# A change to a kernel

A Trainium2 kernel in raw Bass. Each change is traced through the code before it is run; then its result is given, and at the end why.

## The inputs

From the reference program:

~~~python
D_MODEL = 1024
BATCH = 1
SEQ = 256
DEPTH = 2
N_ATTN = (DEPTH + 1) // 2
N_LRU = DEPTH // 2
N_DENSE = (DEPTH + 1) // 2
N_MOE = DEPTH // 2
N_HEADS = 8
HEAD_DIM = D_MODEL // N_HEADS // 2
V_DIM = 2 * HEAD_DIM
Q_BLOCK = 128
SCALE = HEAD_DIM ** -0.5
NEG_INF = -1e30
NUM_BUCKETS = 32
MAX_EXACT = NUM_BUCKETS // 2
MAX_DISTANCE = 128
D_RNN = 1280
N_LRU_BLOCKS = 10
LRU_BLOCK = D_RNN // N_LRU_BLOCKS
CONV_WIDTH = 4
LRU_C = 8.0
D_FF = 2816
N_EXPERTS = 8
TOP_K = 2
D_FF_EXPERT = 3584
NORM_EPS = 1e-6
SUBLN_EPS = 1e-5
kernel_name = "hybrid_diffattn_rglru_moe"
~~~

The reference program's inputs, by name, type and shape:

~~~text
x: float32 [1, 256, 1024]
norm_mix: float32 [2, 1024]
norm_ffn: float32 [2, 1024]
norm_final: float32 [1024]
rel_bias: float32 [32, 8]
attn_w_qkv: float32 [1, 1024, 3072]
attn_w_o: float32 [1, 1024, 1024]
attn_lambda_q1: float32 [1, 64]
attn_lambda_k1: float32 [1, 64]
attn_lambda_q2: float32 [1, 64]
attn_lambda_k2: float32 [1, 64]
attn_subln: float32 [1, 128]
lru_w_in: float32 [1, 1024, 2560]
lru_conv_w: float32 [1, 4, 1280]
lru_conv_b: float32 [1, 1280]
lru_gate_a_w: float32 [1, 10, 128, 128]
lru_gate_a_b: float32 [1, 1280]
lru_gate_x_w: float32 [1, 10, 128, 128]
lru_gate_x_b: float32 [1, 1280]
lru_lambda: float32 [1, 1280]
lru_w_out: float32 [1, 1280, 1024]
ffn_w_gate: float32 [1, 1024, 2816]
ffn_w_up: float32 [1, 1024, 2816]
ffn_w_down: float32 [1, 2816, 1024]
moe_router: float32 [1, 1024, 8]
moe_w_gate: float32 [1, 8, 1024, 3584]
moe_w_up: float32 [1, 8, 1024, 3584]
moe_w_down: float32 [1, 8, 3584, 1024]
~~~

## The kernel

This version passes the check below. Parts that the changes do not touch are left out, as marked.

~~~python
import math
from contextlib import ExitStack
import numpy as np
import concourse.bass as bass
from concourse import mybir
F32 = mybir.dt.float32
F32R = mybir.dt.float32r
BF16 = mybir.dt.bfloat16
I32 = mybir.dt.int32
ALU = mybir.AluOpType
ACT = mybir.ActivationFunctionType
AX_X = mybir.AxisListType.X
P = 128
# ... lines 14 to 19 left out
def build_trunk(nc, x, norm_mix, norm_ffn, norm_final, rel_bias, w_qkv, w_o, lq1, lk1, lq2, lk2, subln,
                w_in, conv_w, conv_b, ga_w, ga_b, gx_w, gx_b, lam_p, w_out,
                f_gate, f_up, f_down, router, m_gate, m_up, m_down, out):
    _, S, D = x.shape
    NB = S // P
    KC = D // P
    HEADS = rel_bias.shape[1]
    BUCKETS = rel_bias.shape[0]
    HD = lq1.shape[1]
    VD = 2 * HD
    SCALE = HD ** -0.5
    LAM_INIT = 0.8 - 0.6 * math.exp(0.0)
    R = w_out.shape[1]
    RB = R // P
    FF = f_gate.shape[2]
    E = m_gate.shape[1]
# ... lines 36 to 39 left out
    XP = 3
# ... lines 41 to 44 left out
    def cols4(w, half, c0):
        return w.rearrange("(c p) n -> p c n", p=P)[:, 4 * half:4 * half + 4, c0:c0 + 512]
    def cols8(w, c0):
        return w.rearrange("(c p) n -> p c n", p=P)[:, :, c0:c0 + 256]
    def rows2(w, r0):
        return w[r0:r0 + 256, :].rearrange("(s p) n -> p s n", p=P)
# ... lines 51 to 59 stand in the diff
    fg, fu, fd = f_gate[0], f_up[0], f_down[0]
# ... lines 61 to 73 left out
    P_IN = len(static)
# ... lines 75 to 109 left out
    rel_scratch = nc.dram_tensor("rel_scratch", [HEADS, 3 * P], F32).ap()
    with ExitStack() as ctx:
        def sb(name, shape, dt=F32):
            return ctx.enter_context(nc.sbuf_tensor(name, shape, dt))
        def sem(name):
            return ctx.enter_context(nc.semaphore(name))
# ... lines 116 to 118 left out
        xres = sb("xres", [P, NB, D])
        hn = sb("hn", [P, NB, D])
# ... lines 121 to 124 left out
        work = sb("work", [P, 10760])
        ident = sb("ident", [P, P])
        iota_s = sb("iota_s", [P, P])
# ... lines 128 to 134 stand in the diff
        nt = small[:, 6:8]
        lam_e = small[:, 10:12]
        ntmp = small[:, 12:14]
# ... lines 138 to 141 left out
        gab = prm[:, 5 * RB:6 * RB]
# ... lines 143 to 148 stand in the diff
        er = small[:, 176:184].rearrange("p (h k) -> p h k", h=2)
        oss = small[:, 184:248].rearrange("p (k n) -> p k n", k=4)
# ... lines 151 to 153 left out
        combs = small[:, 276:276 + NB * (E + XP + 2)].rearrange("p (b n) -> p b n", b=NB)
# ... lines 155 to 157 left out
        counts = small[:, 328:336]
# ... lines 159 to 166 left out
        subln_b = work[:, 10496:10624]
        lamv = work[:, 9728:9984].rearrange("p (k n) -> p k n", k=4)
        rows_in = work[:, 9984:10112]
        rel_in = work[:, 10112:10120]
# ... lines 171 to 173 left out
        rel_row = work[0:HEADS, 8192:8192 + 3 * P]
        flip = work[:, 10240:10368]
        bias_up = work[:, 4096:6144]
        act_f = work[:, 0:1024].rearrange("p (b n) -> p b n", b=NB)
        aT_hi = split[:, 0:1024].rearrange("p (s t) -> p s t", s=4)
# ... lines 179 to 185 stand in the diff
        xb = work[:, 10240:10240 + 2 * 259].rearrange("p (n t) -> p n t", n=2)
# ... lines 187 to 193 stand in the diff
        xtf = work[:, 704:2752].rearrange("p (c t) -> p c t", c=KC)
        rt_b = [work[:, 512 + 16 * k:528 + 16 * k].rearrange("p (b e) -> p b e", b=NB) for k in range(12)]
# ... lines 196 to 207 left out
        sel16 = sb("sel16", [P, NB, E], BF16)
        ps = ctx.enter_context(nc.psum_tensor("ps", [P, 8, 512], F32))
# ... lines 210 to 216 stand in the diff
        x_ready, sq_ready, var_ready, root_ready, hn_ready = (sem("x_ready"), sem("sq_ready"), sem("var_ready"),
                                                              sem("root_ready"), sem("hn_ready"))
        xt_ps, xt_hi_ok, xt_lo_ok = sem("xt_ps"), sem("xt_hi_ok"), sem("xt_lo_ok")
        prm_ps, prm_ok, rel_ps, rel_row_ok = sem("prm_ps"), sem("prm_ok"), sem("rel_ps"), sem("rel_row_ok")
        flip_ps, bias_ok = sem("flip_ps"), sem("bias_ok")
        lam_dot, lam_exp, decay_exp, decay_in = sem("lam_dot"), sem("lam_exp"), sem("decay_exp"), sem("decay_in")
        q_out, k_out, v_out_a, v_out_d = sem("q_out"), sem("k_out"), sem("v_out_a"), sem("v_out_d")
        s_done, masked, exp_done, probs = sem("s_done"), sem("masked"), sem("exp_done"), sem("probs")
        t_done, aT_ok, o_done, o_out = sem("t_done"), sem("aT_ok"), sem("o_done"), sem("o_out")
        ovar, oroot, on_ready = sem("ovar"), sem("oroot"), sem("on_ready")
        fs, fa, ft, fh, fl = sem("f_silu"), sem("f_act"), sem("f_tr"), sem("f_hi"), sem("f_lo")
# ... lines 228 to 233 stand in the diff
                                                          sem("pos_ps"), sem("route_ok"))
        dl_ok, de_ok, h_hi_ok, h_lo_ok = sem("dl_ok"), sem("de_ok"), sem("h_hi_ok"), sem("h_lo_ok")
        oh_ok, oht_ps, oht_ok = sem("oh_ok"), sem("oht_ps"), sem("oht_ok")
        gat_ps, gat_hi, gat_lo = sem("gat_ps"), sem("gat_hi"), sem("gat_lo")
        es_ok, ea_ok, et_ps, eh_ok, el_ok = sem("es_ok"), sem("ea_ok"), sem("et_ps"), sem("eh_ok"), sem("el_ok")
        ys_hi, ys_lo, sc_ps, sc_ok, out_done = sem("ys_hi"), sem("ys_lo"), sem("sc_ps"), sem("sc_ok"), sem("out_done")
# ... lines 240 to 246 stand in the diff
                    sp.wait_ge(lo_ready, uses * PASS + (n - land_back(n) + 1))
                dst = land(n)[:, 0:src.shape[1] * src.shape[2]]
# ... lines 249 to 259 stand in the diff
                    sp.dma_start(gain[:, :], norm_ffn[0:1, :].to_broadcast([P, D])).then_inc(in_gain, 16)
                if n == P_IN - 3:
                    sp.wait_ge(hn_ready, 4)
                    sp.dma_start(gain[:, :], norm_mix[1:2, :].to_broadcast([P, D])).then_inc(in_gain, 16)
                    sp.dma_start(wga, ga_w[0].rearrange("n d e -> d n e")).then_inc(in_lru, 16)
# ... lines 265 to 283 left out
            for b in range(NB):
                sp.wait_ge(hn_ready, 9 + b)
                sp.dma_start(out[0, b * P:(b + 1) * P, :], hn[:, b, :]).then_inc(out_done, 16)
            sp.wait_ge(out_done, 16 * NB)
# ... lines 288 to 300 stand in the diff
            nc.gpsimd.iota(iota_s[:, :], pattern=[[1, P]], base=0, channel_multiplier=0,
# ... lines 302 to 305 left out
        def _(act):
            links = [0]
            done = [0]
            def copy(out, in_):
                return nc.scalar.activation(out, in_, ACT.Copy)
            def hi_upto(n):
                while done[0] <= min(n, P_MOE - 1):
                    k = done[0]
                    act.wait_ge(landed[land_slot(k)], 16 * landings(k))
                    if k >= half_back(k):
                        act.wait_ge(piece_used, k - half_back(k) + 1)
                    copy(w_hi[:, half_slot(k), :], land(k)).then_inc(hi_ready, 1)
# ... lines 318 to 327 stand in the diff
                act.wait_ge(var_ready, t + 1)
                nc.scalar.activation(sd, nt, ACT.Sqrt).then_inc(root_ready, 1)
            def xt_split(count, banks, c0):
                for j, b in enumerate(banks):
                    act.wait_ge(xt_ps, count + j + 1)
                    copy(xt_hi[:, c0 + 2 * j:c0 + 2 * j + 2, :],
                         ps[:, b, :].rearrange("p (c t) -> p c t", c=2)).then_inc(xt_hi_ok, 1)
            def exps(h):
                act.wait_ge(masked, 4 * (h + 1))
                for c in range(2):
                    for b in range(2):
                        seg = ex[:, h % 2, c, 256 * (1 - b):256 + 128 * (1 - b)]
                        k = 2 * c + b
                        nc.scalar.activation(seg, seg, ACT.Exp, bias=mx[:, h % 2, k:k + 1], scale=-1.0,
                                             accum_out=es[:, h % 2, k:k + 1]).then_inc(exp_done, 1)
            def aT_out(h):
                act.wait_ge(t_done, h + 1)
                if h >= 2:
                    act.wait_ge(o_done, h - 1)
                copy(aT[:, h % 2, :], ps[:, 2, 0:384]).then_inc(aT_ok, 1)
            def o_evac(h):
                act.wait_ge(o_done, h + 1)
                copy(hn[:, :, P * h:P * h + P],
                     ps[:, 3, 0:256].rearrange("p (b n) -> p b n", b=NB)).then_inc(o_out, 1)
            def q_evac(n, k):
                act.wait_ge(piece_used, n + 1)
                copy(qT[:, 2 * k:2 * k + 2, :], ps[:, 0, :].rearrange("p (h t) -> p h t", h=2)).then_inc(q_out, 1)
            def v_evac(n, part):
                act.wait_ge(piece_used, n + 1)
                copy(v[:, 0, 512 * part:512 * part + 512], ps[:, 0, :]).then_inc(v_out_a, 1)
            def head_root(k):
# ... lines 359 to 422 stand in the diff
            nc.scalar.activation(lt[:, 1, :], lt[:, 0, :], ACT.Exp, scale=-1.0).then_inc(de_ok, 1)
            hi_upto(P_FFN + 2)
# ... lines 425 to 446 left out
            hi_upto(P_IN + 2)
# ... lines 448 to 464 stand in the diff
                                         bias=gxb[:, b:b + 1]).then_inc(ri_ok, 1)
                    nc.scalar.activation(rg[:, m, :], ps[:, 2, 256 * m:256 * m + 256], ACT.Sigmoid,
                                         bias=gab[:, b:b + 1]).then_inc(act_link, 1)
                    links[0] += 1
                act.wait_ge(act_link, links[0])
                for m in range(2):
# ... lines 471 to 478 stand in the diff
                                     ACT.Gelu_apprx_tanh).then_inc(gelu_ok, 1)
                hi_upto(P_IN + RB // 2 + j + 3)
            for j in range(RB // 2):
                act.wait_ge(y_ok, j + 1)
                copy(yT_hi[:, 2 * j:2 * j + 2, :], gate[:, 2 * j:2 * j + 2, :]).then_inc(yh_ok, 1)
# ... lines 484 to 545 left out
        def _(dve):
            links = [0]
            done = [0]
            V = nc.vector
            def link(ins):
                links[0] += 1
                ins.then_inc(dve_link, 1)
                dve.wait_ge(dve_link, links[0])
            def lo_upto(n):
                while done[0] <= min(n, P_MOE - 1):
                    k = done[0]
                    dve.wait_ge(hi_ready, k + 1)
                    V.tensor_tensor(w_lo[:, half_slot(k), :], land(k), w_hi[:, half_slot(k), :].bitcast(F32),
                                    ALU.subtract).then_inc(lo_ready, 1)
                    done[0] += 1
            def rsqrt(out, var, root_of, tmp, step=link):
# ... lines 562 to 564 left out
                step(V.tensor_scalar(tmp, tmp, -0.5, 1.5, ALU.mult, ALU.add))
# ... lines 566 to 573 stand in the diff
                for b in range(NB):
                    V.scalar_tensor_tensor(hn[:, b, :], xres[:, b, :], rstd[:, b:b + 1], gain[:, :],
                                           ALU.mult, ALU.mult).then_inc(hn_ready, 1)
            def xt_split(count, banks, c0):
                for j, b in enumerate(banks):
                    dve.wait_ge(xt_hi_ok, count + j + 1)
                    V.tensor_tensor(xt_lo[:, c0 + 2 * j:c0 + 2 * j + 2, :], ps[:, b, :].rearrange("p (c t) -> p c t", c=2),
                                    xt_hi[:, c0 + 2 * j:c0 + 2 * j + 2, :].bitcast(F32),
                                    ALU.subtract).then_inc(xt_lo_ok, 1)
            def mask(h):
# ... lines 584 to 588 left out
                for c in range(2):
                    for b in range(2):
                        n0, n1 = 256 * (1 - b), 256 + 128 * (1 - b)
# ... lines 592 to 605 left out
            def k_evac(n, k):
                dve.wait_ge(piece_used, n + 1)
                V.tensor_copy(kT[:, 2 * k:2 * k + 2, :], ps[:, 1, :].rearrange("p (h t) -> p h t", h=2)).then_inc(k_out, 1)
            def v_evac(n, part):
                dve.wait_ge(piece_used, n + 1)
                V.tensor_copy(v[:, 1, 512 * part:512 * part + 512], ps[:, 1, :]).then_inc(v_out_d, 1)
            def head_norm(k):
# ... lines 613 to 627 left out
            def add_to_x(banks):
                for k, bank in enumerate(banks):
# ... lines 630 to 637 stand in the diff
            V.memset(rel_row[:, S:3 * P], NEG / SCALE)
            for k in range(BUCKETS):
# ... lines 640 to 701 stand in the diff
            dve.wait_ge(de_ok, 1)
            link(V.tensor_scalar(lt[:, 2, :], lt[:, 1, :], 2.0, None, ALU.add))
# ... lines 704 to 707 left out
            for k in range(15, 1, -2):
                link(V.scalar_tensor_tensor(lt[:, 3, :], lt[:, 3, :], 1.0 / k, lt[:, 2, :], ALU.add, ALU.mult))
            link(V.scalar_tensor_tensor(lt[:, 3, :], lt[:, 3, :], 1.0, lt[:, 1, :], ALU.add, ALU.mult))
# ... lines 711 to 716 stand in the diff
            norm(1)
            xt_split(8, range(4), 0)
# ... lines 719 to 746 left out
            def times(j):
                dve.wait_ge(ri_ok, 2 * j + 2)
                V.tensor_tensor(ix[:, 2 * j:2 * j + 2, :], ig, xc[:, j % 2], ALU.mult).then_inc(ix_ok, 1)
            for j in range(RB // 2):
                lo_upto(P_IN + j + 2)
                dve.wait_ge(xb_ok, j + 1)
                if j >= 2:
                    dve.wait_ge(ri_ps, j - 1)
                for m in range(2):
                    b = 2 * j + m
                    V.tensor_scalar(xc[:, j % 2, m, :], xb[:, m, 3:3 + S], cvw[:, 3, b:b + 1], cvb[:, b:b + 1],
                                    ALU.mult, ALU.add).then_inc(dve_link, 1)
                links[0] += 2
                dve.wait_ge(dve_link, links[0])
                for tap in range(3):
# ... lines 762 to 770 left out
                    if tap < 2:
                        dve.wait_ge(dve_link, links[0])
                if j:
                    times(j - 1)
# ... lines 775 to 796 stand in the diff
                dve.wait_ge(gelu_ok, j + 1)
                V.tensor_tensor(pair, pair, hs[:, 2 * j:2 * j + 2, :], ALU.mult).then_inc(y_ok, 1)
# ... lines 799 to 817 left out
            def bc(a):
                return a.to_broadcast([P, NB, E])
            def over_blocks(a):
                return a.unsqueeze(1).to_broadcast([P, NB, E])
            lg, eq, oh1, oh2, comb, sel, tmp = rt_b[0], rt_b[1], rt_b[2], rt_b[3], rt_b[4], rt_b[5], rt_b[6]
            m1, m2, mi = rt_b[7][:, :, 0:1], rt_b[7][:, :, 1:2], rt_b[7][:, :, 2:3]
            diff, e2, g1, g2 = (rt_b[8][:, :, k:k + 1] for k in range(4))
# ... lines 825 to 835 left out
            link(V.scalar_tensor_tensor(lg, oh1, -3e38, lg, ALU.mult, ALU.add))
            top(lg, m2, oh2)
# ... lines 838 to 851 stand in the diff
            link(V.tensor_scalar(slots[:, :, 0:E], tmp, -1.0, None, ALU.add))
            def build_onehot(col, step):
                step(V.tensor_copy(g_cur.unsqueeze(2), col))
# ... lines 855 to 862 stand in the diff
                link(V.scalar_tensor_tensor(pick, ranks, float(k + 1), counts, ALU.is_equal, ALU.mult))
                link(V.tensor_tensor(tmp, slots[:, :, 0:E], over_blocks(pick), ALU.mult))
# ... lines 865 to 940 left out
            for k, bank in enumerate((M0, M1, SB_, TB)):
                b, half = divmod(k, 2)
# ... lines 943 to 947 left out
        def _(pe):
# ... lines 949 to 954 left out
                return ins
# ... lines 956 to 965 stand in the diff
            def project4(n, banks, half, c_of=0, close=None):
                wh, wl = (w.rearrange("p (c n) -> p c n", c=4) for w in piece(n))
                for c in range(4):
                    for b, bank in enumerate(banks):
                        t = slice(P * b, P * b + P)
                        ins = mm3(ps[:, bank, :], xt_hi[:, 4 * half + c, t], xt_lo[:, 4 * half + c, t],
                                  wh[:, c, :], wl[:, c, :], half == 0 and c == 0, half == 1 and c == 3)
                ins.then_inc(piece_used, 1)
            def down(n, banks, ah, al, subs, first, last):
                wh, wl = (w.rearrange("p (s n) -> p s n", s=2) for w in piece(n))
                for s, sub in enumerate(subs):
                    for k, bank in enumerate(banks):
                        b, half = divmod(k, 2)
                        t, o = slice(P * b, P * b + P), slice(512 * half, 512 * half + 512)
# ... lines 980 to 993 stand in the diff
                pe.wait_ge(q_out, h // 2 + 1)
                pe.wait_ge(k_out, h // 2 + 1)
                for c in range(2):
                    rows = slice(HD * c, HD * c + HD)
                    T.matmul(ps[:, 4 + c, 0:256], qT[rows, h, P:S], kT[rows, h, 0:S], start=True, stop=True)
                    ins = T.matmul(ps[:, 4 + c, 256:384], qT[rows, h, 0:P], kT[rows, h, 0:P], start=True, stop=True)
                ins.then_inc(s_done, 1)
            def turn(h):
                pe.wait_ge(probs, h + 1)
                if h:
                    pe.wait_ge(aT_ok, h)
                for k in range(3):
                    ins = T.transpose(ps[:, 2, P * k:P * k + P], ex[:, h % 2, 0, P * k:P * k + P], ident[:, :])
                ins.then_inc(t_done, 1)
            def values(h):
# ... lines 1009 to 1015 left out
                T.matmul(ps[:, 3, 0:P], a[:, 256:384], v[:, 0, e], start=True, stop=True)
# ... lines 1017 to 1086 stand in the diff
            pe.wait_ge(on_ready, 2)
            pe.wait_ge(aT_ok, 8)
            pe.wait_ge(o_out, 8)
            transpose_hn((2, 3), 4)
# ... lines 1091 to 1099 stand in the diff
                    for s in range(subs):
                        ins = T.transpose(ps[:, 2 + b, P * s:P * s + P], act_f[:, b, P * s:P * s + P], ident[:, :])
# ... lines 1102 to 1110 left out
            for i in range(FC + 1):
# ... lines 1112 to 1114 left out
                if last:
                    narrow(f_gate_at(i), (0, 1))
# ... lines 1117 to 1122 stand in the diff
                if i:
# ... lines 1124 to 1128 left out
                else:
                    project4(f_up_at(i), (2, 3), 0)
                    project4(f_up_at(i) + 1, (2, 3), 1)
# ... lines 1132 to 1140 stand in the diff
                if j:
                    pe.wait_ge(t_ok, 2 * j)
# ... lines 1143 to 1146 left out
                ins.then_inc(ri_ps, 1)
# ... lines 1148 to 1154 stand in the diff
                if j >= 2:
# ... lines 1156 to 1159 left out
            pe.wait_ge(t_ok, RB)
# ... lines 1161 to 1168 stand in the diff
                for c in range(KC):
# ... lines 1170 to 1179 left out
            def gather():
                for h, banks in ((h_hi, (M0, M1)), (h_lo, (GB, SB_))):
                    for j, bank in enumerate(banks):
                        for m in range(4):
                            c = 4 * j + m
                            for b in range(NB):
                                ins = T.matmul(ps[:, bank, P * m:P * m + P], h[:, b, P * c:P * c + P], onehot[:, b, :],
                                               start=b == 0, stop=b == NB - 1)
                        ins.then_inc(gat_ps, 1)
            def scatter():
                for k, bank in enumerate((M0, M1, SB_, TB)):
                    b, half = divmod(k, 2)
                    o = slice(512 * half, 512 * half + 512)
                    T.matmul(ps[:, bank, :], onehotT[:, P * b:P * b + P], y_hi[:, o], start=True, stop=False)
                    T.matmul(ps[:, bank, :], onehotT[:, P * b:P * b + P], y_lo[:, o], start=False,
# ... lines 1195 to 1202 stand in the diff
                def slot(j):
# ... lines 1204 to 1290 left out
~~~

## The check

Each version is built for the chip and then run in the instruction-level simulator with its race detector on. The run must end, and the outputs must be finite and agree with the reference within bounds. A version can fail by a data race, a semaphore race, a deadlock, NaN or inf, wrong values, a read of memory that it has not written, or a refusal by the build. The simulator fills memory that was never written with NaN and refuses most reads of bytes that still belong to an earlier tile.

## Change 1, to the kernel above

~~~diff
--- before.py
+++ after.py
@@ -51,9 +51,9 @@
     static = []
     wq = w_qkv[0]
     for part in range(2):
-        for pair in range(2):
-            static += [cols8(wq, 512 * part + 256 * pair), cols8(wq, D + 512 * part + 256 * pair)]
-        static += [cols4(wq, h, 2 * D + 512 * part) for h in range(2)]
+        qk = [[cols8(wq, 512 * part + 256 * pair), cols8(wq, D + 512 * part + 256 * pair)] for pair in range(2)]
+        vs = [cols4(wq, h, 2 * D + 512 * part) for h in range(2)]
+        static += qk[0] + vs + qk[1]
     P_WO = len(static)
     static += [cols4(w_o[0], h, 512 * g) for h in range(2) for g in range(2)]
     P_FFN = len(static)
@@ -128,7 +128,7 @@
         tri = sb("tri", [P, P], BF16)
         ones = sb("ones", [P, P], BF16)
         rw = sb("rw", [P, KC, E])
-        small = sb("small", [P, 360])
+        small = sb("small", [P, 376])
         neg_lam = small[:, 0:1]
         ss = small[:, 2:4]
         rstd = small[:, 4:6]
@@ -143,6 +143,8 @@
         gxb = prm[:, 6 * RB:7 * RB]
         lamp = prm[:, 7 * RB:8 * RB]
         decay = small[:, 96:96 + RB]
+        decay2 = small[:, 360:360 + RB]
+        warm = small[:, 370:375]
         lt = small[:, 110:110 + 5 * RB].rearrange("p (k n) -> p k n", k=5)
         mx = small[:, 160:168].rearrange("p (h k) -> p h k", h=2)
         es = small[:, 168:176].rearrange("p (h k) -> p h k", h=2)
@@ -179,7 +181,8 @@
         aT_lo = split[:, 1024:2048].rearrange("p (s t) -> p s t", s=4)
         rt = work[:, 0:2560].rearrange("p (n t) -> p n t", n=RB)
         ix = work[:, 2560:5120].rearrange("p (n t) -> p n t", n=RB)
-        gate = work[:, 5120:7680].rearrange("p (n t) -> p n t", n=RB)
+        ra = work[:, 5120:7680].rearrange("p (n t) -> p n t", n=RB)
+        gate = work[:, 0:2560].rearrange("p (n t) -> p n t", n=RB)
         wga = work[:, 7680:8960].rearrange("p (n e) -> p n e", n=RB)
         wgx = work[:, 8960:10240].rearrange("p (n e) -> p n e", n=RB)
         hs = work[:, 7680:10240].rearrange("p (n t) -> p n t", n=RB)
@@ -187,7 +190,6 @@
         xc = hn[:, 0, :].rearrange("p (j n t) -> p j n t", j=2, n=2)
         rg = hn[:, 1, 0:512].rearrange("p (n t) -> p n t", n=2)
         ig = hn[:, 1, 512:1024].rearrange("p (n t) -> p n t", n=2)
-        qq = hn[:, :, :].rearrange("p b n -> p (b n)")[:, 0:1280].rearrange("p (n t) -> p n t", n=RB // 2)
         yT_hi = split[:, 0:2560].rearrange("p (n t) -> p n t", n=RB)
         yT_lo = split[:, 2560:5120].rearrange("p (n t) -> p n t", n=RB)
         act_e = work[:, 0:512]
@@ -210,7 +212,7 @@
         GB, UB, TB, SB_, M0, M1, D0, D1 = range(8)
         landed = [sem(f"landed{s}") for s in range(XR + WR)]
         hi_ready, lo_ready, piece_used = sem("hi_ready"), sem("lo_ready"), sem("piece_used")
-        in_x, in_small, in_gain, in_lru, in_rel, rel_out = (sem("in_x"), sem("in_small"), sem("in_gain"),
+        in_x, in_table, in_small, in_gain, in_lru, in_rel, rel_out = (sem("in_x"), sem("in_table"), sem("in_small"), sem("in_gain"),
                                                             sem("in_lru"), sem("in_rel"), sem("rel_out"))
         consts, late_consts = sem("consts"), sem("late_consts")
         dve_link, act_link, pool_link = sem("dve_link"), sem("act_link"), sem("pool_link")
@@ -228,6 +230,7 @@
         xb_zero, gexp_in, gexp_ok = sem("xb_zero"), sem("gexp_in"), sem("gexp_ok")
         cur_ok = sem("cur_ok")
         xb_ok, xc_ok, ri_ps, ri_ok, ix_ok = sem("xb_ok"), sem("xc_ok"), sem("ri_ps"), sem("ri_ok"), sem("ix_ok")
+        a_ok = sem("a_ok")
         t_ok, sqt_ok, gelu_ok, y_ok, yh_ok, yl_ok = (sem("t_ok"), sem("sqt_ok"), sem("gelu_ok"), sem("y_ok"),
                                                      sem("yh_ok"), sem("yl_ok"))
         xtf_a, xtf_d, log_ps, sel_ok, pos_ps, route_ok = (sem("xtf_a"), sem("xtf_d"), sem("log_ps"), sem("sel_ok"),
@@ -240,7 +243,8 @@
         block = ctx.enter_context(nc.Block())
         @block.sync
         def _(sp):
-            sp.dma_start(xres[:, :, :], x[0].rearrange("(b p) n -> p b n", p=P)).then_inc(in_x, 16)
+            for b in range(NB):
+                sp.dma_start(xres[:, b, :], x[0, b * P:(b + 1) * P, :]).then_inc(in_x, 16)
             sp.dma_start(gain[:, :], norm_mix[0:1, :].to_broadcast([P, D])).then_inc(in_gain, 16)
             def load(n, src, uses=0):
                 if n >= WR:
@@ -249,11 +253,6 @@
                 sp.dma_start(dst.rearrange("p (c n) -> p c n", c=src.shape[1]), src).then_inc(landed[land_slot(n)], 16)
             for n in range(WR):
                 load(n, static[n])
-            sp.wait_ge(rel_row_ok, 1)
-            sp.dma_start(rel_scratch, rel_row).then_inc(rel_out, 16)
-            sp.wait_ge(rel_out, 16)
-            skew = bass.AP(rel_scratch.tensor, 0, [[1, P], [3 * P, HEADS], [1, S]])
-            sp.dma_start(bias_up, skew).then_inc(in_rel, 16)
             for n in range(WR, P_MOE):
                 if n == P_FFN + 3:
                     sp.wait_ge(on_ready, 2)
@@ -288,13 +287,28 @@
         @block.gpsimd
         def _(pool):
             nc.gpsimd.memset(ident[:, :], 0.0).then_inc(pool_link, 1)
+            nc.gpsimd.memset(flip, 0.0).then_inc(pool_link, 1)
             nc.gpsimd.memset(tri[:, :], 0.0).then_inc(pool_link, 1)
-            nc.gpsimd.memset(flip, 0.0).then_inc(pool_link, 1)
             pool.wait_ge(pool_link, 3)
             nc.gpsimd.affine_select(out=ident[:, :], in_=ident[:, :], compare_op=ALU.not_equal, fill=1.0,
                                     base=0, pattern=[[-1, P]], channel_multiplier=1).then_inc(consts, 1)
             nc.gpsimd.affine_select(out=flip, in_=flip, compare_op=ALU.not_equal, fill=1.0,
                                     base=1 - P, pattern=[[1, P]], channel_multiplier=1).then_inc(consts, 1)
+            with nc.allow_non_contiguous_dma(reason="small parameters"):
+                pool.dma_start(rel_in[0:BUCKETS, :], rel_bias).then_inc(in_table, 16)
+                rows = [(conv_w[0, j].rearrange("(n p) -> n p", p=P), RB) for j in range(4)]
+                rows += [(a[0].rearrange("(n p) -> n p", p=P), RB) for a in (conv_b, ga_b, gx_b, lam_p)]
+                for k, (src, n) in enumerate(rows):
+                    pool.dma_start(rows_in[k * RB:k * RB + n, :], src).then_inc(in_small, 16)
+                for k, a in enumerate((lq1, lk1, lq2, lk2)):
+                    pool.dma_start(lamv[:, k, :], a[0:1, :].to_broadcast([P, HD])).then_inc(in_small, 16)
+                pool.dma_start(subln_b, subln[0:1, :].to_broadcast([P, VD])).then_inc(in_small, 16)
+                pool.dma_start(rw[:, :, :], router[0].rearrange("(c p) e -> p c e", p=P)).then_inc(in_small, 16)
+            pool.wait_ge(rel_row_ok, 1)
+            pool.dma_start(rel_scratch, rel_row).then_inc(rel_out, 16)
+            pool.wait_ge(rel_out, 16)
+            skew = bass.AP(rel_scratch.tensor, 0, [[1, P], [3 * P, HEADS], [1, S]])
+            pool.dma_start(bias_up, skew).then_inc(in_rel, 16)
             nc.gpsimd.affine_select(out=tri[:, :], in_=tri[:, :], compare_op=ALU.is_ge, fill=1.0,
                                     base=0, pattern=[[-1, P]], channel_multiplier=1).then_inc(late_consts, 1)
             nc.gpsimd.memset(ones[:, :], 1.0).then_inc(late_consts, 1)
@@ -318,10 +332,15 @@
                     done[0] += 1
             def square_sums(t):
                 if t:
-                    act.wait_ge(x_ready, t)
+                    nc.scalar.activation(warm[:, t:t + 1], nt[:, 0:1], ACT.Sqrt)
                 else:
-                    act.wait_ge(in_x, 16)
+                    act.wait_ge(consts, 1)
+                    nc.scalar.activation(warm[:, 0:1], ident[:, 0:1], ACT.Sqrt)
                 for b in range(NB):
+                    if t:
+                        act.wait_ge(x_ready, 2 * (t - 1) + b + 1)
+                    else:
+                        act.wait_ge(in_x, 16 * (b + 1))
                     nc.scalar.activation(hn[:, b, :], xres[:, b, :], ACT.Square,
                                          accum_out=ss[:, b:b + 1]).then_inc(sq_ready, 1)
             def root(t):
@@ -359,64 +378,56 @@
                 act.wait_ge(ovar, k + 1)
                 nc.scalar.activation(oss[:, 1, 8 * k:8 * k + 8], oss[:, 0, 8 * k:8 * k + 8],
                                      ACT.Sqrt).then_inc(oroot, 1)
-            with nc.allow_non_contiguous_dma(reason="small parameters"):
-                rows = [(conv_w[0, j].rearrange("(n p) -> n p", p=P), RB) for j in range(4)]
-                rows += [(a[0].rearrange("(n p) -> n p", p=P), RB) for a in (conv_b, ga_b, gx_b, lam_p)]
-                for k, (src, n) in enumerate(rows):
-                    act.dma_start(rows_in[k * RB:k * RB + n, :], src).then_inc(in_small, 16)
-                act.dma_start(rel_in[0:BUCKETS, :], rel_bias).then_inc(in_small, 16)
-                for k, a in enumerate((lq1, lk1, lq2, lk2)):
-                    act.dma_start(lamv[:, k, :], a[0:1, :].to_broadcast([P, HD])).then_inc(in_small, 16)
-                act.dma_start(subln_b, subln[0:1, :].to_broadcast([P, VD])).then_inc(in_small, 16)
-                act.dma_start(rw[:, :, :], router[0].rearrange("(c p) e -> p c e", p=P)).then_inc(in_small, 16)
             square_sums(0)
             root(0)
+            hi_upto(2)
+            xt_split(0, range(4), 0)
+            hi_upto(3)
+            q_evac(0, 0)
+            hi_upto(6)
+            v_evac(3, 0)
+            hi_upto(7)
             act.wait_ge(lam_dot, 2)
             nc.scalar.activation(lam_e, lam_e, ACT.Exp).then_inc(lam_exp, 1)
-            hi_upto(2)
-            xt_split(0, range(4), 0)
-            q_evac(0, 0)
-            hi_upto(4)
-            q_evac(2, 1)
-            hi_upto(7)
-            v_evac(5, 0)
             exps(0)
-            hi_upto(8)
-            q_evac(6, 2)
-            hi_upto(9)
+            q_evac(4, 1)
             aT_out(0)
             exps(1)
+            hi_upto(8)
+            hi_upto(9)
+            o_evac(0)
+            aT_out(1)
+            exps(2)
+            q_evac(6, 2)
             hi_upto(10)
-            o_evac(0)
-            exps(2)
-            aT_out(1)
-            hi_upto(11)
-            q_evac(8, 3)
             o_evac(1)
             aT_out(2)
             exps(3)
-            hi_upto(12)
+            hi_upto(11)
             o_evac(2)
             aT_out(3)
-            hi_upto(14)
-            v_evac(11, 1)
+            exps(4)
+            hi_upto(12)
             o_evac(3)
-            exps(4)
-            head_root(0)
-            xt_split(4, (6, 7), 0)
+            v_evac(9, 1)
             aT_out(4)
             exps(5)
+            hi_upto(13)
+            head_root(0)
+            q_evac(10, 3)
             o_evac(4)
-            hi_upto(15)
+            hi_upto(14)
             aT_out(5)
             exps(6)
+            xt_split(4, (6, 7), 0)
             o_evac(5)
+            hi_upto(15)
             aT_out(6)
             exps(7)
             o_evac(6)
+            hi_upto(16)
             aT_out(7)
             o_evac(7)
-            hi_upto(16)
             head_root(1)
             xt_split(6, (2, 3), 4)
             act.wait_ge(dl_ok, 1)
@@ -448,17 +459,13 @@
             square_sums(2)
             root(2)
             xt_split(12, range(4), 0)
-            for j in range(RB // 2):
-                act.wait_ge(piece_used, P_IN + j + 1)
-                if j:
-                    act.wait_ge(xc_ok, j)
-                else:
-                    act.wait_ge(xb_zero, 1)
-                copy(xb[:, :, 3:3 + S], ps[:, j % 2, :].rearrange("p (n t) -> p n t", n=2)).then_inc(xb_ok, 1)
-                hi_upto(P_IN + j + 3)
+            def recurrence_gates(j):
                 act.wait_ge(ri_ps, j + 1)
                 if j:
                     act.wait_ge(ix_ok, j)
+                    act.wait_ge(a_ok, 2 * j)
+                else:
+                    act.wait_ge(decay_in, 2)
                 for m in range(2):
                     b = 2 * j + m
                     nc.scalar.activation(ig[:, m, :], ps[:, 3, 256 * m:256 * m + 256], ACT.Sigmoid,
@@ -471,8 +478,27 @@
                     b = 2 * j + m
                     nc.scalar.activation(rt[:, b, :], rg[:, m, :], ACT.Tanh,
                                          scale=decay[:, b:b + 1]).then_inc(t_ok, 1)
+                for m in range(2):
+                    b = 2 * j + m
+                    nc.scalar.activation(ra[:, b, :], rg[:, m, :], ACT.Exp,
+                                         scale=decay2[:, b:b + 1]).then_inc(a_ok, 1)
+            for j in range(RB // 2):
+                act.wait_ge(piece_used, P_IN + j + 1)
+                if j:
+                    act.wait_ge(xc_ok, j)
+                else:
+                    act.wait_ge(xb_zero, 1)
+                copy(xb[:, :, 3:3 + S], ps[:, j % 2, :].rearrange("p (n t) -> p n t", n=2)).then_inc(xb_ok, 1)
+                if j:
+                    recurrence_gates(j - 1)
+                hi_upto(P_IN + j + 3)
+            hi_upto(P_IN + RB // 2 + 3)
+            recurrence_gates(RB // 2 - 1)
             act.wait_ge(t_ok, RB)
-            nc.scalar.activation(hs, rt, ACT.Sqrt, scale=-1.0).then_inc(sqt_ok, 1)
+            for g in range(2):
+                n0, n1 = g * RB // 2, (g + 1) * RB // 2
+                nc.scalar.activation(hs[:, n0:n1, :], rt[:, n0:n1, :], ACT.Sqrt, scale=-1.0).then_inc(sqt_ok, 1)
+            act.wait_ge(sqt_ok, 2)
             for j in range(RB // 2):
                 act.wait_ge(piece_used, P_IN + RB // 2 + j + 1)
                 nc.scalar.activation(gate[:, 2 * j:2 * j + 2, :], ps[:, 6 + j % 2, :].rearrange("p (n t) -> p n t", n=2),
@@ -566,8 +592,8 @@
                 step(V.tensor_tensor(out, out, tmp, ALU.mult))
             def norm(t):
                 dve.wait_ge(sq_ready, 2 * t + 2)
-                link(V.tensor_scalar(nt, ss, 1.0 / D, 1e-6, ALU.mult, ALU.add))
-                V.tensor_copy(ntmp, nt).then_inc(var_ready, 1)
+                V.tensor_scalar(nt, ss, 1.0 / D, 1e-6, ALU.mult, ALU.add).then_inc(var_ready, 1)
+                dve.wait_ge(var_ready, t + 1)
                 dve.wait_ge(root_ready, t + 1)
                 rsqrt(rstd, nt, sd, ntmp)
                 dve.wait_ge(in_gain, 16 * (t + 1))
@@ -630,8 +656,12 @@
                     b, half = divmod(k, 2)
                     xs = xres[:, b, 512 * half:512 * half + 512]
                     ins = V.tensor_tensor(xs, xs, ps[:, bank, :], ALU.add)
-                    if k == 3:
+                    if half == 1:
                         ins.then_inc(x_ready, 1)
+            norm(0)
+            lo_upto(0)
+            xt_split(0, range(4), 0)
+            lo_upto(1)
             dve.wait_ge(rel_ps, 1)
             link(V.tensor_scalar(relT, ps[0:HEADS, 6, 0:BUCKETS], 1.0 / SCALE, None, ALU.mult))
             buckets = [bucket_of(n, BUCKETS, BUCKETS // 2, 128) for n in range(S)]
@@ -640,62 +670,59 @@
                 n0, n1 = buckets.index(k), S - buckets[::-1].index(k)
                 ins = V.tensor_copy(rel_row[:, S - n1:S - n0], relT[:, k:k + 1].to_broadcast([HEADS, n1 - n0]))
             ins.then_inc(rel_row_ok, 1)
-            dve.wait_ge(in_small, 16 * 15)
+            lo_upto(2)
+            k_evac(1, 0)
+            lo_upto(3)
+            dve.wait_ge(in_small, 16 * 14)
             for k in range(2):
                 V.tensor_tensor_reduce(out=lamj, in0=lamv[:, 2 * k, :], in1=lamv[:, 2 * k + 1, :], scale=1.0, scalar=0.0,
                                        op0=ALU.mult, op1=ALU.add, accum_out=lam_e[:, k:k + 1]).then_inc(lam_dot, 1)
                 dve.wait_ge(lam_dot, k + 1)
             V.tensor_scalar(subln_b, subln_b, 1.0 - LAM_INIT, None, ALU.mult).then_inc(dve_link, 1)
             links[0] += 1
-            norm(0)
-            lo_upto(0)
-            xt_split(0, range(4), 0)
-            lo_upto(2)
             dve.wait_ge(prm_ps, 1)
             V.tensor_copy(prm, ps[:, 7, 0:8 * RB]).then_inc(prm_ok, 1)
-            dve.wait_ge(lam_exp, 1)
-            V.scalar_tensor_tensor(neg_lam, lam_e[:, 1:2], -LAM_INIT, lam_e[:, 0:1], ALU.add,
-                                   ALU.subtract).then_inc(dve_link, 1)
-            links[0] += 1
-            lo_upto(3)
-            k_evac(1, 0)
-            lo_upto(5)
-            k_evac(3, 1)
+            lo_upto(4)
             dve.wait_ge(flip_ps, 1)
             V.tensor_copy(bias, ps[:, 4:8, :].rearrange("p a (h t) -> p (a h) t", h=2)).then_inc(bias_ok, 1)
+            v_evac(3, 0)
+            lo_upto(5)
+            mask(0)
+            lo_upto(6)
+            dve.wait_ge(lam_exp, 1)
+            link(V.scalar_tensor_tensor(neg_lam, lam_e[:, 1:2], -LAM_INIT, lam_e[:, 0:1], ALU.add, ALU.subtract))
+            mix(0)
+            mask(1)
             lo_upto(7)
-            v_evac(5, 0)
-            mask(0)
+            mix(1)
+            k_evac(5, 1)
+            mask(2)
             lo_upto(8)
-            mix(0)
+            mix(2)
+            mask(3)
             lo_upto(9)
-            mask(1)
+            mix(3)
             k_evac(7, 2)
+            mask(4)
             lo_upto(10)
-            mix(1)
-            mask(2)
+            mix(4)
+            v_evac(9, 1)
+            mask(5)
             lo_upto(11)
-            mix(2)
-            k_evac(9, 3)
-            mask(3)
+            mix(5)
+            head_norm(0)
+            k_evac(11, 3)
             lo_upto(12)
-            mix(3)
-            lo_upto(14)
-            v_evac(11, 1)
-            mask(4)
-            head_norm(0)
-            mix(4)
+            mask(6)
             xt_split(4, (6, 7), 0)
-            mask(5)
-            mix(5)
-            mask(6)
             mix(6)
-            lo_upto(15)
+            lo_upto(13)
             mask(7)
             mix(7)
-            lo_upto(16)
+            lo_upto(15)
             head_norm(1)
             xt_split(6, (2, 3), 4)
+            lo_upto(16)
             dve.wait_ge(prm_ok, 1)
             link(V.tensor_scalar(lt[:, 0, :], lamp, -1.0, None, ALU.mult))
             V.tensor_tensor(lt[:, 0, :], lt[:, 0, :], lamp, ALU.max).then_inc(dl_ok, 1)
@@ -711,6 +738,7 @@
             link(V.tensor_scalar(lt[:, 4, :], lamp, -1.0, 0.0, ALU.mult, ALU.max))
             link(V.scalar_tensor_tensor(lt[:, 4, :], lt[:, 3, :], 2.0, lt[:, 4, :], ALU.mult, ALU.add))
             V.tensor_scalar(decay, lt[:, 4, :], -4.0, None, ALU.mult).then_inc(decay_in, 1)
+            V.tensor_scalar(decay2, lt[:, 4, :], -8.0, None, ALU.mult).then_inc(decay_in, 1)
             dve.wait_ge(piece_used, P_FFN)
             add_to_x((6, 7, 0, 1))
             lo_upto(P_FFN + 2)
@@ -775,22 +803,18 @@
             lo_upto(P_IN + RB // 2 + 2)
             dve.wait_ge(xc_ok, RB // 2)
             times(RB // 2 - 1)
-            dve.wait_ge(t_ok, RB)
-            dve.wait_ge(ix_ok, RB // 2)
+            dve.wait_ge(a_ok, RB)
             for g in range(2):
                 n0, n1 = g * RB // 2, (g + 1) * RB // 2
-                link(V.tensor_scalar(qq, rt[:, n0:n1, :], -1.0, 1.0, ALU.mult, ALU.add))
-                link(V.reciprocal(qq, qq))
-                dve.wait_ge(sqt_ok, 1)
-                link(V.scalar_tensor_tensor(hs[:, n0:n1, :], hs[:, n0:n1, :], 2.0, qq, ALU.mult, ALU.mult))
-                link(V.scalar_tensor_tensor(rt[:, n0:n1, :], rt[:, n0:n1, :], 1.0, qq, ALU.add, ALU.mult))
+                dve.wait_ge(sqt_ok, g + 1)
+                link(V.scalar_tensor_tensor(hs[:, n0:n1, :], ra[:, n0:n1, :], 1.0, hs[:, n0:n1, :], ALU.add, ALU.mult))
+                link(V.tensor_tensor(ix[:, n0:n1, :], ix[:, n0:n1, :], hs[:, n0:n1, :], ALU.mult))
                 lo_upto(P_IN + RB // 2 + 3 + g)
-                link(V.tensor_tensor(ix[:, n0:n1, :], ix[:, n0:n1, :], hs[:, n0:n1, :], ALU.mult))
                 for n in range(n0, n1):
-                    V.tensor_tensor_scan(hs[:, n, :], rt[:, n, :], ix[:, n, :], 0.0, ALU.mult,
+                    V.tensor_tensor_scan(hs[:, n, :], ra[:, n, :], ix[:, n, :], 0.0, ALU.mult,
                                          ALU.add).then_inc(dve_link, 1)
                     links[0] += 1
-                lo_upto(P_IN + RB // 2 + 5 + g)
+                lo_upto(P_IN + RB // 2 + 4 + g)
             dve.wait_ge(dve_link, links[0])
             for j in range(RB // 2):
                 pair = gate[:, 2 * j:2 * j + 2, :]
@@ -838,14 +862,6 @@
             V.tensor_tensor(diff, m2, m1, ALU.subtract).then_inc(gexp_in, 1)
             link(V.tensor_tensor(sel, oh1, oh2, ALU.add))
             V.tensor_copy(sel16[:, :, :], sel).then_inc(sel_ok, 1)
-            dve.wait_ge(gexp_ok, 1)
-            link(V.tensor_scalar(g1, e2, 1.0, None, ALU.add))
-            link(V.reciprocal(g1, g1))
-            link(V.tensor_tensor(g2, e2, g1, ALU.mult))
-            link(V.tensor_tensor(oh1, oh1, bc(g1), ALU.mult))
-            link(V.tensor_tensor(oh2, oh2, bc(g2), ALU.mult))
-            link(V.tensor_tensor(comb, oh1, oh2, ALU.add))
-            V.tensor_copy(combs[:, :, 1:1 + E], comb)
             dve.wait_ge(pos_ps, 1)
             link(V.scalar_tensor_tensor(tmp, ps[:, M1, 0:NB * E].rearrange("p (b e) -> p b e", b=NB), 1.0, sel,
                                         ALU.add, ALU.mult))
@@ -855,8 +871,16 @@
                 for b in range(NB):
                     V.tensor_scalar(onehot[:, b, :], iota_s[:, :], g_cur[:, b:b + 1], None,
                                     ALU.is_equal).then_inc(oh_ok, 1)
+            link(V.tensor_scalar(counts, ps[:, M1, NB * E:(NB + 1) * E], float(P), None, ALU.is_gt))
             build_onehot(slots[:, :, 0:1], link)
-            link(V.tensor_scalar(counts, ps[:, M1, NB * E:(NB + 1) * E], float(P), None, ALU.is_gt))
+            dve.wait_ge(gexp_ok, 1)
+            link(V.tensor_scalar(g1, e2, 1.0, None, ALU.add))
+            link(V.reciprocal(g1, g1))
+            link(V.tensor_tensor(g2, e2, g1, ALU.mult))
+            link(V.tensor_tensor(oh1, oh1, bc(g1), ALU.mult))
+            link(V.tensor_tensor(oh2, oh2, bc(g2), ALU.mult))
+            link(V.tensor_tensor(comb, oh1, oh2, ALU.add))
+            V.tensor_copy(combs[:, :, 1:1 + E], comb)
             link(V.tensor_tensor_scan(ranks, rt_b[9][:, 0, :], counts, 0.0, ALU.mult, ALU.add))
             V.tensor_scalar(passes.bitcast(I32), ranks[0:1, E - 1:E], float(E), None, ALU.add)
             for k in range(XP):
@@ -956,10 +980,12 @@
             def piece(n):
                 pe.wait_ge(lo_ready, n + 1)
                 return w_hi[:, half_slot(n), :], w_lo[:, half_slot(n), :]
-            def project8(n, bank):
+            def project8(n, bank, xt_from=None):
                 wh, wl = (w.rearrange("p (c n) -> p c n", c=KC) for w in piece(n))
                 for m in range(2):
                     for c in range(KC):
+                        if xt_from is not None and m == 0 and c % 2 == 0:
+                            pe.wait_ge(xt_lo_ok, xt_from + c // 2 + 1)
                         ins = mm3(ps[:, bank, 256 * m:256 * m + 256], xt_hi[:, c, :], xt_lo[:, c, :],
                                   wh[:, c, P * m:P * m + P], wl[:, c, P * m:P * m + P], c == 0, c == KC - 1, True)
                 ins.then_inc(piece_used, 1)
@@ -980,14 +1006,16 @@
                         ins = mm3(ps[:, bank, :], ah[:, sub, t], al[:, sub, t], wh[:, s, o], wl[:, s, o],
                                   first and s == 0, last and s == 1)
                 ins.then_inc(piece_used, 1)
-            def transpose_hn(banks, c0):
-                for j, bank in enumerate(banks):
-                    for m in range(2):
-                        c = c0 + 2 * j + m
-                        for b in range(NB):
-                            o = 256 * m + P * b
+            def transpose_hn(banks, c0, norm=None):
+                for b in range(NB):
+                    if norm is not None:
+                        pe.wait_ge(hn_ready, 2 * norm + b + 1)
+                    for j, bank in enumerate(banks):
+                        for m in range(2):
+                            c, o = c0 + 2 * j + m, 256 * m + P * b
                             ins = T.transpose(ps[:, bank, o:o + P], hn[:, b, P * c:P * c + P], ident[:, :])
-                    ins.then_inc(xt_ps, 1)
+                        if b == NB - 1:
+                            ins.then_inc(xt_ps, 1)
             def scores(h):
                 if h:
                     pe.wait_ge(masked, 4 * h)
@@ -1017,70 +1045,65 @@
                 T.matmul(ps[:, 3, P:2 * P], a[:, 0:128], v[:, 0, e], start=True, stop=False)
                 T.matmul(ps[:, 3, P:2 * P], a[:, 128:256], v[:, 1, e], start=False, stop=True).then_inc(o_done, 1)
             pe.wait_ge(consts, 2)
-            pe.wait_ge(in_small, 16 * 15)
+            transpose_hn(range(4), 0, norm=0)
+            pe.wait_ge(in_table, 16)
             T.transpose(ps[0:HEADS, 6, 0:BUCKETS], rel_in[0:BUCKETS, :], ident[0:BUCKETS, 0:BUCKETS]).then_inc(rel_ps, 1)
+            pe.wait_ge(xt_lo_ok, 1)
+            project8(0, 0, xt_from=0)
+            project8(1, 1)
+            pe.wait_ge(in_small, 16 * 14)
             T.transpose(ps[:, 7, 0:8 * RB], rows_in[0:8 * RB, :], ident[0:8 * RB, 0:8 * RB]).then_inc(prm_ps, 1)
-            pe.wait_ge(hn_ready, 2)
-            transpose_hn(range(4), 0)
-            pe.wait_ge(xt_lo_ok, 4)
-            project8(0, 0)
-            project8(1, 1)
             pe.wait_ge(q_out, 1)
-            project8(2, 0)
             pe.wait_ge(k_out, 1)
-            project8(3, 1)
+            project4(2, (0, 1), 0)
             pe.wait_ge(in_rel, 16)
             pe.wait_ge(prm_ok, 1)
             for k in range(4):
                 ins = T.matmul(ps[:, 4 + k, :], flip, bias_up[:, 512 * k:512 * k + 512], start=True, stop=True)
             ins.then_inc(flip_ps, 1)
-            pe.wait_ge(q_out, 2)
-            pe.wait_ge(k_out, 2)
-            project4(4, (0, 1), 0)
-            project4(5, (0, 1), 1)
+            project4(3, (0, 1), 1)
             pe.wait_ge(bias_ok, 1)
             scores(0)
             pe.wait_ge(v_out_a, 1)
-            project8(6, 0)
+            project8(4, 0)
             scores(1)
             turn(0)
             pe.wait_ge(v_out_d, 1)
+            project8(5, 1)
+            values(0)
+            scores(2)
+            turn(1)
+            project8(6, 0)
+            values(1)
+            scores(3)
+            turn(2)
+            pe.wait_ge(k_out, 2)
             project8(7, 1)
-            scores(2)
-            values(0)
-            turn(1)
-            pe.wait_ge(q_out, 3)
-            project8(8, 0)
-            scores(3)
-            values(1)
-            turn(2)
-            pe.wait_ge(k_out, 3)
-            project8(9, 1)
             values(2)
+            scores(4)
             turn(3)
-            pe.wait_ge(q_out, 4)
-            pe.wait_ge(k_out, 4)
-            project4(10, (0, 1), 0)
-            project4(11, (0, 1), 1)
+            project4(8, (0, 1), 0)
             values(3)
-            scores(4)
+            project4(9, (0, 1), 1)
+            scores(5)
+            turn(4)
+            pe.wait_ge(v_out_a, 2)
+            pe.wait_ge(v_out_d, 2)
+            project8(10, 0)
+            values(4)
+            project8(11, 1)
             pe.wait_ge(on_ready, 1)
             transpose_hn((6, 7), 0)
-            turn(4)
-            scores(5)
+            scores(6)
+            turn(5)
             pe.wait_ge(xt_lo_ok, 6)
-            pe.wait_ge(v_out_a, 2)
-            pe.wait_ge(v_out_d, 2)
             def attn_out(n, half, g):
                 project4(n, ((6, 0), (7, 1))[g], half)
             attn_out(P_WO, 0, 0)
-            values(4)
-            turn(5)
-            scores(6)
+            values(5)
+            scores(7)
+            turn(6)
             attn_out(P_WO + 1, 0, 1)
-            values(5)
-            turn(6)
-            scores(7)
             values(6)
             turn(7)
             values(7)
@@ -1091,9 +1114,8 @@
             pe.wait_ge(xt_lo_ok, 8)
             attn_out(P_WO + 2, 1, 0)
             attn_out(P_WO + 3, 1, 1)
-            pe.wait_ge(hn_ready, 4)
-            transpose_hn(range(4), 0)
-            pe.wait_ge(xt_lo_ok, 12)
+            transpose_hn(range(4), 0, norm=1)
+            pe.wait_ge(xt_lo_ok, 10)
             def turn_chunk(i, subs):
                 for b in range(NB):
                     pe.wait_ge(fa, 2 * i + b + 1)
@@ -1117,6 +1139,8 @@
                     turn_chunk(i - 1, 4)
                 else:
                     project4(f_gate_at(i), (0, 1), 0)
+                    if i == 0:
+                        pe.wait_ge(xt_lo_ok, 12)
                     if i:
                         turn_chunk(i - 1, 4)
                     project4(f_gate_at(i) + 1, (0, 1), 1)
@@ -1132,9 +1156,7 @@
             turn_chunk(FC, 2)
             pe.wait_ge(fl, 2 * FC + 2)
             down(f_down_at(FC), (4, 5, 6, 7), aT_hi, aT_lo, (0, 1), False, True)
-            pe.wait_ge(hn_ready, 6)
-            transpose_hn(range(4), 0)
-            pe.wait_ge(xt_lo_ok, 16)
+            transpose_hn(range(4), 0, norm=2)
             pe.wait_ge(in_lru, 32)
             def gates(j):
                 pe.wait_ge(xc_ok, j + 1)
@@ -1148,7 +1170,7 @@
             for j in range(RB // 2):
                 if j >= 2:
                     pe.wait_ge(xb_ok, j - 1)
-                project8(P_IN + j, j % 2)
+                project8(P_IN + j, j % 2, xt_from=None if j else 12)
                 if j:
                     gates(j - 1)
             for j in range(RB // 2):
@@ -1161,8 +1183,7 @@
             for j in range(RB // 2):
                 pe.wait_ge(yl_ok, j + 1)
                 down(P_OUT + j, (2, 3, 4, 5), yT_hi, yT_lo, (2 * j, 2 * j + 1), j == 0, j == RB // 2 - 1)
-            pe.wait_ge(hn_ready, 8)
-            transpose_hn(range(4), 0)
+            transpose_hn(range(4), 0, norm=3)
             pe.wait_ge(xtf_a, 2)
             pe.wait_ge(xtf_d, 2)
             for b in range(NB):
@@ -1195,8 +1216,8 @@
                              stop=True).then_inc(sc_ps, 1)
             pe.wait_ge(h_lo_ok, 2)
             pe.wait_ge(oh_ok, 2)
+            gather()
             pe.wait_ge(route_ok, 1)
-            gather()
             total = T.value_load(passes.bitcast(I32), min_val=E, max_val=E + XP)
             T.sem_inc(et_ps, 1)
             with T.Fori(0, total) as p:
~~~

### Trace

1. Hunks in order.
 - Piece order per part becomes q0, k0, v, v, q1, k1, giving q/k pieces 0,1 / 4,5 / 6,7 / 10,11 and v pieces 2,3 / 8,9.
 - `small` grows to 376; `decay2` is 360:370, `warm` 370:375.
 - `ra` takes work 5120:7680; `gate` moves to 0:2560; `qq` goes.
 - New semaphores are `in_table` and `a_ok`.
 - `xres` loads by two DMAs on `in_x`.
 - Small loads and the rel_scratch round trip move to the Pool queue.
 - `square_sums` warms Sqrt and waits per block; `add_to_x` increments `x_ready` twice.
 - ACT, DVE and PE attention orders change.
 - Recurrence gates are skewed by one on ACT, and the decay comes from Exp.
 - `norm` drops a copy.
 - `transpose_hn` goes block by block; `project8` takes `xt_from`.
 - Router weights are computed after the one-hot; `gather()` precedes the `route_ok` wait.

2. Names and counts. The tuple `in_x, in_table, in_small, in_gain, in_lru, in_rel, rel_out` has seven targets and seven sems. `in_small` receives 8 rows + 4 lambdas + subln + router = 14, and the waits say `16 * 14`. `in_table` receives 16. Both are waits for a total, so no partial count matters there.

3. Attention banks. Pieces 2,3 write banks 0,1 after `q_out` 1 and `k_out` 1. Piece 4 writes bank 0 after `v_out_a` 1, piece 5 bank 1 after `v_out_d` 1. Does piece 6 overwrite unread bank 0? `scores(2)` comes first and waits `q_out, h // 2 + 1` = 2. Piece 8 follows `scores(4)`, which waits 3 and 3. Pieces 10 and 11 follow both v waits of 2. The banks are ordered.

4. Can the attention order deadlock? The half-slot distance is not printed; take 3, the tightest consistent with `hi_upto(2)` before any use. First trip: `hi_upto(6)` needs piece 3 used. PE reaches it after flip, which needs `prm_ok` and `in_rel`; DVE supplies rel_row, k_evac(1), lo 3 and prm before it waits on flip. Middle: `hi_upto(10)` needs piece 7, behind turn(2); DVE's mix(2) follows lo 8, and ACT's exps(2) came earlier. Last: `hi_upto(14)` needs piece 11 (lo 11 done); `hi_upto(16)` needs piece 13, whose lo 13 precedes mask(7). Every wait has an earlier producer on these lines.

5. Partial transposed operands. `project8(0, 0, xt_from=0)` waits `xt_lo_ok` c//2+1 before chunk c, and bank 0 was freed at count 1. Piece 1 on bank 1 starts after count 4. In the FFN, count 10 covers chunks 0 to 3 and banks 0,1; 12 is awaited before the second half. In the LRU, 13 to 16 are awaited inside piece P_IN. `hn_ready` 2*norm+1 implies all of `add_to_x` finished, since norm waits both square sums.

6. Recurrence. t = tanh(-4sr), so (1+t)/(1-t) = exp(-8sr), which is `decay2`; 2·sqrt(-t)/(1-t) = (1+a)·sqrt(-t), which is the new product. `rg` is rewritten only after `a_ok` 2j, `ig` after `ix_ok` j, and PE banks 2,3 after `t_ok` 2j. `gate` overwrites rt only after `sqt_ok` 2, and DVE no longer reads rt. The `ix_ok` wait of DVE is gone, but a `link` on a later DVE instruction stands before ix is read.
 For j = 4 ACT copies xb, runs gates(3), then P_IN+7, P_IN+8 and gates(4). P_IN+8 needs at most piece P_IN+5, whose lo exists. No cycle appears.

7. Router. `counts` reads bank M1 before `build_onehot`; `oh_ok` 2 therefore follows the last M1 read, and gather may write M1. `combs` is written later on the same queue, and its readers are not printed.

8. Warm reads. `ident[:, 0:1]` is read after `consts` 1, the first of two increments made by Pool affine_selects in issue order. `nt[:, 0:1]` at t ≥ 1 was written before `var_ready` t, which ACT awaited in `root`. The next DVE write of nt waits for `sq_ready`, raised by later ACT work. Column 374 is the last of `warm`.

9. `x_ready`: three adds give 2, 4, 6, matching waits 1,2 / 3,4 / 5,6. If `square_sums` runs for t = 4, the waits there would be 7 and 8. The lines after the final `enumerate((M0, M1, SB_, TB))` are left out and unchanged, so this stays open and carries no verdict.

10. The two loads of x. The lines are `for b in range(NB): sp.dma_start(xres[:, b, :], ...).then_inc(in_x, 16)`, with no wait between the two. The reader is `act.wait_ge(in_x, 16 * (b + 1))`, then Square of `xres[:, b, :]`. With b = 0 the threshold is 16 out of a total of 32. Who can supply those 16? Each 128-partition DMA posts sixteen separate +1 increments, one from each SDMA engine as its share lands. The Trainium skill (DMA: Bandwidth & Descriptors) states that when two DMAs in flight share one semaphore, the wait for the first can pass before the first has fully landed, because the later one's early engines fill the count. It also says completion is not FIFO per issuing engine.
 Example: engine 15 is slow. Engines 0 to 14 finish DMA 0 (15), engine 0 finishes its share of DMA 1 (16), and ACT reads partitions of `xres[:, 0, :]` not yet written.
 Is there another wait? `consts` 1 concerns Pool only, and the warm activation touches neither DMA. Nothing closes it. The old version had one DMA and a wait for its full 16. The other printed shared DMA sems wait for totals, or, as with `in_gain`, issue the next load only after a consumer's wait.

11. Weighing. The fault in step 10 is met at the first compute on x: a wait of 16 that increments of two unordered DMAs can meet. It is a semaphore race first, and the data race on xres is its consequence. The open count in step 9 would come much later. The remaining doubt is whether the detector treats two DMAs of one queue as ordered. The forecast is a semaphore race on `in_x`.

Verdict before the run: it fails with a semaphore race (chance of passing: 27 in 100).

### Result

The version failed with a semaphore race.

~~~text
SemaphoreRace: Activation (I-828) waits for semaphore $110 in_x >= 16, which can be met by SP (I-52) (incremented it to 16) and also by SP (I-53) (incremented it to 32): on hardware the wait may pass after either.
~~~

## Trying a fix

Step 10 found this fault. The message's `in_x` >= 16 is the Activation wait for `xres[:, 0, :]`; I-52 and I-53 are SP's two loads, still sharing that semaphore. The repair gives each load its own semaphore, which keeps both loads in flight and the per-block wait.

~~~diff
--- before.py
+++ after.py
@@ -215,4 +215,5 @@
         in_x, in_table, in_small, in_gain, in_lru, in_rel, rel_out = (sem("in_x"), sem("in_table"), sem("in_small"), sem("in_gain"),
                                                             sem("in_lru"), sem("in_rel"), sem("rel_out"))
+        x_landed = [in_x] + [sem(f"in_x{b}") for b in range(1, NB)]
         consts, late_consts = sem("consts"), sem("late_consts")
         dve_link, act_link, pool_link = sem("dve_link"), sem("act_link"), sem("pool_link")
@@ -245,5 +246,5 @@
         def _(sp):
             for b in range(NB):
-                sp.dma_start(xres[:, b, :], x[0, b * P:(b + 1) * P, :]).then_inc(in_x, 16)
+                sp.dma_start(xres[:, b, :], x[0, b * P:(b + 1) * P, :]).then_inc(x_landed[b], 16)
             sp.dma_start(gain[:, :], norm_mix[0:1, :].to_broadcast([P, D])).then_inc(in_gain, 16)
             def load(n, src, uses=0):
@@ -341,5 +342,5 @@
                         act.wait_ge(x_ready, 2 * (t - 1) + b + 1)
                     else:
-                        act.wait_ge(in_x, 16 * (b + 1))
+                        act.wait_ge(x_landed[b], 16)
                     nc.scalar.activation(hn[:, b, :], xres[:, b, :], ACT.Square,
                                          accum_out=ss[:, b:b + 1]).then_inc(sq_ready, 1)
~~~

Each wait for 16 now has one possible supplier, the full increment of the load whose block is read next, so neither load can stand in for the other. One more semaphore is allocated, a small demand. The main risk is a fault hidden behind this one: if `square_sums` runs for t = 4, its waits on `x_ready` would be 7 and 8, and any further increments stand in left-out lines. If it runs there and those give only one, the kernel ends in a deadlock. Chance of passing: 50 in 100.

The patched version failed with a data race.

~~~text
RaceCondition: Single-core race (core 0)
WRITE(hn) without proper synchronization with prior op READ(hn) which is DVE instruction #346, but this WRITE is only synchronized with DVE instructions through #345.
Prior Instruction I-2214 : DVE TensorTensor wait:S[ri_ok]>=2 out=[dt.float32@work_set+2560:[[10760, 128], [1, 512]]] in=[dt.float32@hn_set+1536:[[2048, 128], [1, 512]], dt.float32@hn_set:[[2048, 128], [1, 512]]] op=AluOpType.mult  update:S[ix_ok]++1
[cut]
~~~

### A second try, on top of the first

The `in_x` message is gone, and a race it hid now shows. The message is cut before it names the writer of `hn`. Its prior read, I-2214 or DVE #346, is `times(0)`, reading `ig` and `xc[:, 0]`. The write is likely the convolution of j = 2 into `xc[:, 0]`. Once `gates` 1 on ACT, with its `ix_ok` wait, preceded the copy raising `xb_ok` to 3; change 1 moved `recurrence_gates(1)` behind that copy, so it proves only `xc_ok` 2, through #345. A repair needs `ix_ok` j - 1 on DVE before `xc` is rewritten. Step 9's count may need mending too: if `square_sums` runs for t = 4, the kernel before passed with `x_ready` 4 there, so its tail would likely add one, making 7, while ACT would wait for 8. A marker in `norm(4)`, behind the tail's adds, avoids the count.

~~~diff
--- before.py
+++ after.py
@@ -233,4 +233,5 @@
         xb_ok, xc_ok, ri_ps, ri_ok, ix_ok = sem("xb_ok"), sem("xc_ok"), sem("ri_ps"), sem("ri_ok"), sem("ix_ok")
         a_ok = sem("a_ok")
+        x_last = sem("x_last")
         t_ok, sqt_ok, gelu_ok, y_ok, yh_ok, yl_ok = (sem("t_ok"), sem("sqt_ok"), sem("gelu_ok"), sem("y_ok"),
                                                      sem("yh_ok"), sem("yl_ok"))
@@ -339,5 +340,7 @@
                     nc.scalar.activation(warm[:, 0:1], ident[:, 0:1], ACT.Sqrt)
                 for b in range(NB):
-                    if t:
+                    if t == 4:
+                        act.wait_ge(x_last, 1)
+                    elif t:
                         act.wait_ge(x_ready, 2 * (t - 1) + b + 1)
                     else:
@@ -593,4 +596,6 @@
                 step(V.tensor_tensor(out, out, tmp, ALU.mult))
             def norm(t):
+                if t == 4:
+                    V.memset(ntmp, 0.0).then_inc(x_last, 1)
                 dve.wait_ge(sq_ready, 2 * t + 2)
                 V.tensor_scalar(nt, ss, 1.0 / D, 1e-6, ALU.mult, ALU.add).then_inc(var_ready, 1)
@@ -782,4 +787,5 @@
                 if j >= 2:
                     dve.wait_ge(ri_ps, j - 1)
+                    dve.wait_ge(ix_ok, j - 1)
                 for m in range(2):
                     b = 2 * j + m
~~~

`ix_ok` j - 1 comes from `times(j - 2)`, issued one iteration earlier on DVE, so the wait cannot deadlock and orders the read before the new `xc`. The memset follows every add in DVE's queue, and `ntmp` has no open reader after the linked rsqrt, so one count covers both blocks whatever the tail gives. It rests on a left-out call `norm(4)`, which `hn_ready` 9 and 10 make likely. Another hidden race of the reordered stages remains the larger doubt. Chance of passing: 66 in 100.

The patched version passed the check.

The pass bears out both repairs: separate semaphores for the loads and `ix_ok` j - 1 before `xc` is rewritten. That the convolution is the writer of `hn` stays inferred, because the message is cut before it names the writer. It was not run on a chip. The second try guessed at left-out lines: no run showed a wait on `x_ready` failing at t = 4, and none tested `x_last` alone. That marker was not shown to be needed.

## Why change 1 failed

At b = 0 a partial count is read while two loads are in flight. The DMA page of the Trainium skill gives the rule: a DMA's 16 arrives as separate increments, and loads from one issuing engine do not complete in FIFO order. The wait at b = 1 needs all 32 and is sound. Before the change, a single load of x and a wait for its full 16 protected these lines. By the skill page a chip would be exposed too: Square could read stale partitions and give a wrong norm.

The second fault has a rule of its own. If the writer is DVE's convolution, as the second try inferred, the check wants an order shown by waits or an explicit drain between DVE's read and a later overwrite of the same bytes, also where both stand in DVE's own queue. Before the change that order reached DVE indirectly, through ACT's order of gates and copy. A wait carries only what its producer had already done or waited for, so moving the copy ahead of the gates took the order away. No run shows that a chip would be exposed to this second race.

The trace in hindsight. Step 6 was incomplete: it checked the reuse of `rg`, `ig`, `gate` and the PSUM banks after the skew, and did not check that DVE rewrites `xc[:, j % 2]` with no wait for `times(j - 2)`. The first try's run showed that gap. Step 10 decided the first failure: it set the threshold of 16 against a possible 32 and found no other wait between the loads and the Square.

Step 4 rested on an assumed half-slot distance ("take 3") and on sampled trips, and step 7 left the readers of `combs` open. The patched version's pass, with the printed attention and router orders unchanged, settles these for the simulator only. Step 9 left possible waits of 7 and 8 on `x_ready` open. The printed runs do not settle them. Step 11's doubt, whether the checker orders two DMAs of one queue, is settled by the message for the increments of these two loads: it does not.

To carry over. When one DMA is split into several so that a consumer can start on the first part, check that no wait for a partial count shares its semaphore with another load in flight. Give each part its own semaphore, wait for the total, or issue the next part only after the wait for the one before. When a stage is moved behind a copy, list the buffers whose reuse was ordered only through that stage, and give each a wait of its own.
